# A change to a kernel

A Trainium2 kernel in Tile for eight cores. Each change is traced through the code before it is run; then its result is given, and at the end why.

## The reference

~~~python
import jax
import jax.numpy as jnp
from jax import lax
import numpy as np
D_MODEL = 2048
BATCH = 1
SEQ = 256
DEPTH = 1
GRID_W = 64
CTX_LEN = 256
HEAD_DIM = 128
N_Q_HEADS = 16
N_KV_HEADS = 4
Q_PER_KV = N_Q_HEADS // N_KV_HEADS
ATTN_WIDTH = N_Q_HEADS * HEAD_DIM
KV_WIDTH = N_KV_HEADS * HEAD_DIM
N_FOURIER_GROUPS = 4
FOURIER_GROUP_DIM = 256
FOURIER_WIDTH = N_FOURIER_GROUPS * FOURIER_GROUP_DIM
N_BRANCHES = 2
Q_END = ATTN_WIDTH
K_END = Q_END + KV_WIDTH
V_END = K_END + KV_WIDTH
F_END = V_END + FOURIER_WIDTH
IN_WIDTH = F_END + N_BRANCHES * D_MODEL
D_FF = 4 * D_MODEL
N_MOD = 6
Q_BLOCK = 128
ROPE_THETA = 10000.0
ROPE_AXIS_PAIRS = HEAD_DIM // 4
EPS = 1e-6
kernel_name = 'hybrid_gqa_fnet_adaln_prefix_block'
def rmsnorm(x, g):
    xf = x.astype(jnp.float32)
    xf = xf * lax.rsqrt(jnp.mean(xf * xf, axis=-1, keepdims=True) + EPS)
    return (xf * g.astype(jnp.float32)).astype(x.dtype)
def modulate(h, shift, scale):
    return h * (1 + scale) + shift
def axial_rope_tables(rows):
    inv = 1.0 / (ROPE_THETA ** (jnp.arange(ROPE_AXIS_PAIRS, dtype=jnp.float32) / ROPE_AXIS_PAIRS))
    row_ang = jnp.arange(rows, dtype=jnp.float32)[:, None] * inv
    col_ang = jnp.arange(GRID_W, dtype=jnp.float32)[:, None] * inv
    ang = jnp.concatenate([
        jnp.broadcast_to(row_ang[:, None, :], (rows, GRID_W, ROPE_AXIS_PAIRS)),
        jnp.broadcast_to(col_ang[None, :, :], (rows, GRID_W, ROPE_AXIS_PAIRS))], axis=-1)
    ang = ang.reshape(rows * GRID_W, 2 * ROPE_AXIS_PAIRS)
    return jnp.cos(ang), jnp.sin(ang)
def apply_rope(x, cos, sin):
    xf = x.astype(jnp.float32).reshape(x.shape[:-1] + (HEAD_DIM // 2, 2))
    x1, x2 = xf[..., 0], xf[..., 1]
    c = cos[None, :, None, :]
    s = sin[None, :, None, :]
    out = jnp.stack([x1 * c - x2 * s, x1 * s + x2 * c], axis=-1)
    return out.reshape(x.shape).astype(x.dtype)
def heads(t, n_heads):
    return t.reshape(t.shape[0], t.shape[1], n_heads, HEAD_DIM)
def block_attention(q, k, v):
    b, n = q.shape[0], q.shape[1]
    nblk = n // Q_BLOCK
    qb = q.reshape(b, nblk, Q_BLOCK, N_KV_HEADS, Q_PER_KV, HEAD_DIM).transpose(1, 0, 2, 3, 4, 5)
    scale = HEAD_DIM ** -0.5
    def one_block(q_blk):
        s = jnp.einsum('bqhgd,bkhd->bhgqk', q_blk, k).astype(jnp.float32) * scale
        p = jax.nn.softmax(s, axis=-1).astype(v.dtype)
        return jnp.einsum('bhgqk,bkhd->bqhgd', p, v)
    o = lax.map(one_block, qb)
    return o.transpose(1, 0, 2, 3, 4, 5).reshape(b, n, ATTN_WIDTH)
def fourier_mix(u):
    b, n = u.shape[0], u.shape[1]
    ug = u.astype(jnp.float32).reshape(b, n, N_FOURIER_GROUPS, FOURIER_GROUP_DIM)
    f = jnp.fft.fft2(ug, axes=(1, 3), norm='ortho').real
    return f.reshape(b, n, FOURIER_WIDTH).astype(u.dtype)
def merge_branches(attn_o, four_in, gate_logits, w_attn_o, w_fourier, w_out):
    a = attn_o @ w_attn_o
    f = fourier_mix(four_in) @ w_fourier
    g_a, g_f = jnp.split(gate_logits, N_BRANCHES, axis=-1)
    return (jax.nn.sigmoid(g_a) * a + jax.nn.sigmoid(g_f) * f) @ w_out
def sq_relu_mlp(h, w1, w2):
    return jnp.square(jax.nn.relu(h @ w1)) @ w2
def setup_float32(seed: int = 0) -> dict:
    key = jax.random.key(0)
    ks = jax.random.split(key, 17)
    def nrm(k, shape, scale):
        return jax.random.normal(k, shape, dtype=jnp.float32) * scale
    return {
        'x': nrm(ks[0], (BATCH, SEQ, D_MODEL), 1.0),
        'c': nrm(ks[1], (BATCH, D_MODEL), 1.0),
        'ctx': nrm(ks[2], (BATCH, CTX_LEN, D_MODEL), 1.0),
        'c_ctx': nrm(ks[3], (D_MODEL,), 1.0),
        'w_ada': nrm(ks[4], (DEPTH, D_MODEL, N_MOD * D_MODEL), 0.5 * D_MODEL ** -0.5),
        'b_ada': nrm(ks[5], (DEPTH, N_MOD * D_MODEL), 0.02),
        'norm1_g': 1.0 + nrm(ks[6], (DEPTH, D_MODEL), 0.02),
        'w_in': nrm(ks[7], (DEPTH, D_MODEL, IN_WIDTH), D_MODEL ** -0.5),
        'q_norm_g': 1.0 + nrm(ks[8], (DEPTH, HEAD_DIM), 0.02),
        'k_norm_g': 1.0 + nrm(ks[9], (DEPTH, HEAD_DIM), 0.02),
        'w_attn_o': nrm(ks[10], (DEPTH, ATTN_WIDTH, D_MODEL), ATTN_WIDTH ** -0.5),
        'w_fourier': nrm(ks[11], (DEPTH, FOURIER_WIDTH, D_MODEL), FOURIER_WIDTH ** -0.5),
        'w_out': nrm(ks[12], (DEPTH, D_MODEL, D_MODEL), D_MODEL ** -0.5),
        'norm2_g': 1.0 + nrm(ks[13], (DEPTH, D_MODEL), 0.02),
        'w1': nrm(ks[14], (DEPTH, D_MODEL, D_FF), D_MODEL ** -0.5),
        'w2': nrm(ks[15], (DEPTH, D_FF, D_MODEL), D_FF ** -0.5),
        'final_norm_g': 1.0 + nrm(ks[16], (D_MODEL,), 0.02),
    }
def reference_float32(x, c, ctx, c_ctx, w_ada, b_ada, norm1_g, w_in, q_norm_g, k_norm_g,
              w_attn_o, w_fourier, w_out, norm2_g, w1, w2, final_norm_g):
    n_lat = x.shape[1]
    ROWS = n_lat // GRID_W
    cos, sin = axial_rope_tables(ROWS)
    xc = ctx
    for l in range(DEPTH):
        need_ctx_out = l < DEPTH - 1
        w_in_l = w_in[l]
        mod = jax.nn.silu(c) @ w_ada[l] + b_ada[l]
        mod_c = jax.nn.silu(c_ctx) @ w_ada[l] + b_ada[l]
        sh1, sc1, g1, sh2, sc2, g2 = jnp.split(mod[:, None, :], N_MOD, axis=-1)
        csh1, csc1, cg1, csh2, csc2, cg2 = jnp.split(mod_c, N_MOD, axis=-1)
        h = modulate(rmsnorm(x, norm1_g[l]), sh1, sc1)
        hc = modulate(rmsnorm(xc, norm1_g[l]), csh1, csc1)
        p = h @ w_in_l
        q = apply_rope(rmsnorm(heads(p[..., :Q_END], N_Q_HEADS), q_norm_g[l]), cos, sin)
        k = apply_rope(rmsnorm(heads(p[..., Q_END:K_END], N_KV_HEADS), k_norm_g[l]), cos, sin)
        v = heads(p[..., K_END:V_END], N_KV_HEADS)
        kc = rmsnorm(heads(hc @ w_in_l[:, Q_END:K_END], N_KV_HEADS), k_norm_g[l])
        vc = heads(hc @ w_in_l[:, K_END:V_END], N_KV_HEADS)
        k_all = jnp.concatenate([k, kc], axis=1)
        v_all = jnp.concatenate([v, vc], axis=1)
        o = block_attention(q, k_all, v_all)
        y = merge_branches(o, p[..., V_END:F_END], p[..., F_END:], w_attn_o[l], w_fourier[l], w_out[l])
        if need_ctx_out:
            qc = rmsnorm(heads(hc @ w_in_l[:, :Q_END], N_Q_HEADS), q_norm_g[l])
            pcr = hc @ w_in_l[:, V_END:]
            oc = block_attention(qc, kc, vc)
            yc = merge_branches(oc, pcr[..., :FOURIER_WIDTH], pcr[..., FOURIER_WIDTH:],
                                w_attn_o[l], w_fourier[l], w_out[l])
            xc = xc + cg1 * yc
            hc2 = modulate(rmsnorm(xc, norm2_g[l]), csh2, csc2)
            xc = xc + cg2 * sq_relu_mlp(hc2, w1[l], w2[l])
        x = x + g1 * y
        h2 = modulate(rmsnorm(x, norm2_g[l]), sh2, sc2)
        x = x + g2 * sq_relu_mlp(h2, w1[l], w2[l])
    return rmsnorm(x, final_norm_g)
_drawn_inputs = setup_float32
def setup_float32(seed=0):
    import zlib
    import numpy as np
    out = dict(_drawn_inputs(seed))
    spreads = {}
    factors = {'ctx': 6.324,
     'norm1_g': 8.0,
     'q_norm_g': 8.0,
     'k_norm_g': 8.0,
     'norm2_g': 5.904,
     'final_norm_g': 2.914}
    for name, (base, spread) in spreads.items():
        noise = np.random.default_rng([zlib.crc32(name.encode()), seed]).standard_normal(out[name].shape)
        drawn = base * np.exp(spread * noise) if base else spread * noise
        out[name] = jnp.asarray(drawn.astype(out[name].dtype))
    for name, factor in factors.items():
        out[name] = (out[name] * factor).astype(out[name].dtype)
    return out
def setup_inputs():
    return {k: jnp.asarray(v).astype(jnp.bfloat16) for k, v in setup_float32(0).items()}
def reference(**inputs):
    out = reference_float32(**{k: v.astype(jnp.float32) for k, v in inputs.items()})
    return jax.tree.map(lambda v: v.astype(jnp.bfloat16), out)
~~~

## The kernel

This version passes the check below. Parts that the changes do not touch are left out, as marked.

~~~python
import numpy as np
import concourse.bass as bass
from concourse import mybir
from concourse.libnrt import PhysicalAddress, get_dma_mask_from_physical, logical_to_physical_core_id
AX = ("core_a", "core_b", "hbm")
BF = mybir.dt.bfloat16
F16 = mybir.dt.float16
F32 = mybir.dt.float32
ACTF = mybir.ActivationFunctionType
OP = mybir.AluOpType
EPS = 1e-6
def input_shard_spec():
    return {
        "x": (None, None, AX),
        "ctx": (None, None, AX),
        "norm1_g": (None, AX),
        "norm2_g": (None, AX),
        "final_norm_g": (AX,),
        "w_attn_o": (None, None, AX),
        "w_fourier": (None, None, AX),
        "w_out": (None, None, AX),
        "w1": (None, None, AX),
        "w2": (None, AX, None),
    }
def _tables():
    p = np.arange(128)
    ident = np.eye(128)
    perm = np.zeros((128, 128))
    for i in range(64):
        perm[2 * i + 1, 2 * i] = -1.0
        perm[2 * i, 2 * i + 1] = 1.0
    inv = 1.0 / (10000.0 ** (np.arange(32) / 32.0))
    t = np.arange(256)
    ang = np.concatenate([(t // 64)[:, None] * inv, (t % 64)[:, None] * inv], axis=1)
    cos = np.repeat(np.cos(ang), 2, axis=1).T
    sin = np.repeat(np.sin(ang), 2, axis=1).T
    th = 2.0 * np.pi * ((t[:, None] * t[None, :]) % 256) / 256.0
    C, S = np.cos(th) / 16.0, np.sin(th) / 16.0
    seq = np.concatenate([C, S], axis=1).reshape(2, 128, 512).transpose(1, 0, 2).reshape(128, 1024)
    ch = np.concatenate([C, -S], axis=1).reshape(2, 128, 512).transpose(1, 0, 2).reshape(128, 1024)
    a = np.concatenate([ident, perm], axis=1).astype(np.float16)
    ex = np.zeros((128, 2, 3))
    ex[:, 0] = [-0.5, 1.0, 0.0]
    ex[:, 1] = [0.0, 0.0, 1.0]
    through = np.concatenate([np.ones((128, 256)), np.zeros((128, 256))], axis=1)
    b = np.concatenate([cos, sin, cos, sin, through], axis=1).astype(np.float16)
    return a, ex.reshape(128, 6).astype(np.float32), b, seq.astype(np.float16), ch.astype(np.float16)
def _target(arm, r):
    ph = logical_to_physical_core_id(arm.logical - arm.logical % 8 + r, arm.node_id_4)
    pa = PhysicalAddress.from_phys(ph, node_id=arm.node_id_4)
    return dict(pid=pa.pnc, routing_id=pa.rid, dma_engine_mask=get_dma_mask_from_physical(int(arm) % 128, ph))
def kernel(tc, ins, outs):
    nc = tc.nc
    G = [list(range(8))]
    ET = mybir.EngineType
    SYNC = mybir.DependencyInfo(mybir.DependencyClass.Sync, mybir.DependencyReason.DATA)
    pid = nc.sync.partition_id()
    out = outs[0]
    ta, tex, tb, tseq, tch = [nc.inline_tensor(t, name=f"tab{i}") for i, t in enumerate(_tables())]
    def kt(ap):
        return ap.rearrange("(t p) c -> p t c", p=128)
    def after(inst, *others):
        for o in others:
            tc.add_manual_dep(inst.ins, o.ins.name, SYNC, reason="pace")
        return inst
    with (
        tc.sbuf_pool(name="sb", bufs=1) as sb,
        tc.sbuf_pool(name="wk", bufs=2) as wk,
        tc.psum_pool(name="ps", bufs=8) as psp,
        tc.manual_schedule(engines={ET.PE, ET.SP, ET.Pool, ET.DVE, ET.Activation}),
    ):
        eps_t = sb.tile([128, 1], F32, name="eps_t")
        nc.vector.memset(eps_t[:], EPS)
        one_t = sb.tile([128, 1], F32, name="one_t")
        nc.vector.memset(one_t[:], 1.0)
        ones = sb.tile([128, 128], BF, name="ones")
        nc.vector.memset(ones[:], 1.0 / 128)
        one8 = sb.tile([8, 128], BF, name="one8")
        nc.vector.memset(one8[:], 1.0)
        def power(dst, src, scale, ex, tmp, n=128):
            nc.scalar.activation(out=tmp, in_=src, func=ACTF.Ln, scale=scale, bias=eps_t[0:n])
            nc.scalar.activation(out=dst, in_=tmp, func=ACTF.Exp, scale=ex)
        def ps():
            return psp.tile([128, 512], F32, name="ps")
        mm = nc.tensor.matmul
        buf = lambda shape, dt, name, tag=None: sb.tile(shape, dt, name=name, **({"tag": tag} if tag else {}))
        xs = buf([128, 4, 256], BF, "xs")
        cst = buf([128, 256], F16, "cst")
        ident, perm = cst[:, 0:128], cst[:, 128:256]
# ... lines 90 to 102 left out
        col = pid * 256
        def load_ada1(s, h, *dep):
            after(nc.sync.dma_start(
                out=wada1[:, 8 * h:8 * h + 8, 256 * s:256 * s + 256],
                in_=kt(wada[1024 * h:1024 * h + 1024, s, bass.ds(col, 256)]),
            ), *dep)
# ... lines 109 to 114 left out
        par = pid % 2
# ... lines 116 to 127 left out
        h2_o = [buf([128, 256], BF, f"h2_o{j}") for j in range(2)]
        h2_a = [o_b[:, 2048 * j:2048 * j + 2048].bitcast(BF).rearrange("p (r f) -> p r f", r=8) for j in range(2)]
        sq2_o, sq2_a = buf([1, 256], BF, "sq2_o"), buf([8, 256], BF, "sq2_a")
        pt_v = [hx_a[:, 2048 * t:2048 * t + 2048].bitcast(BF).rearrange("p (r f) -> p r f", r=8) for t in range(2)]
        fin_o = buf([128, 2, 258], BF, "fin_o")
        nc.vector.memset(fin_o[:], 0.0)
        nc.vector.memset(hc_a[:, 4096:4128], 0.0)
        fin_v = hc_a[:].bitcast(BF).rearrange("p (t r f) -> p t r f", r=8, t=2)
        shared = [ssq_a, hx_a, hc_a, kv_a, fp_a, f_a, o_b, *m_a, sq2_a]
        with tc.collective(replica_groups=G, shared_outs=[t[:] for t in shared], sems=17) as cc:
            sems = list(cc.sems)
            ap = lambda t: t if isinstance(t, bass.AP) else t[:]
            def gather(dst, src, pat, how="repeat"):
                sem = sems.pop(0)
                dst, src = ap(dst), ap(src)
                inc = cc.remote_dma_broadcast_einops(dst, src, remote_sem=sem, **{how: pat})
                cc.wait_inc(sem, inc, acquire=[dst])
            def pair(moves):
                sem = sems.pop(0)
                n = 0
                for arm in tc.SwitchCoreId([ET.Pool]):
                    r = arm.logical % 8
                    xfers = []
                    for dst, own, mate in moves(r % 2):
                        for src, to, half in ((mate, r ^ 1, 0x00FF), (own, r, 0xFF00)):
                            t = _target(arm, to)
                            xfers.append(bass.RemoteDMATransfer(
                                src=src, dsts=[bass.Dst(dst, rid=t["routing_id"], pnc=t["pid"], write_sem=sem.sem)],
                                dma_engine_mask=t["dma_engine_mask"] & half))
                    n = 8 * len(xfers)
                    cc.remote_dma_fused(xfers)
                cc.wait_inc(sem, n, acquire=[m[0] for c in range(2) for m in moves(c)])
            sq4 = []
            for t in range(4):
                junk = wk.tile([128, 256], BF, name="junk", tag="h256")
                if t < 2:
                    sq4.append(nc.scalar.activation(out=junk[:], in_=xs[:, t, :], func=ACTF.Square, accum_out=ssq_o[:, t:t + 1]))
                else:
                    sq4.append(nc.vector.tensor_tensor_reduce(out=junk[:], in0=xs[:, t, :], in1=xs[:, t, :], op0=OP.mult, op1=OP.add,
                                                              scale=1.0, scalar=0.0, accum_out=ssq_o[:, t:t + 1]))
            load_ada1(1, 0, *sq4)
            load_ada1(1, 1)
            wq = buf([128, 16, 256], BF, "wq", "tB")
            nc.sync.dma_start(out=wq[:, 0:8, :], in_=kt(win[0:1024, bass.ds(col, 256)]))
            rope = buf([128, 512], F16, "rope")
            nc.sync.dma_start(out=rope[:], in_=tb[:, 0:512])
            ropekv = buf([128, 512], F16, "ropekv")
            nc.sync.dma_start(out=ropekv[:], in_=tb[:, bass.ds(par * 512 + 512, 512)])
            kvx = buf([128, 3], F32, "kvx")
            nc.sync.dma_start(out=kvx[:], in_=tex[:, bass.ds(par * 3, 3)])
            nc.sync.dma_start(out=rowsn[2:4], in_=r128(ins["norm2_g"][0]))
            nc.sync.dma_start(out=rowsn[4:6], in_=r128(ins["final_norm_g"]))
            nc.sync.dma_start(out=rowsn[6:7], in_=r128(ins["q_norm_g"][0]))
            nc.sync.dma_start(out=rowsn[7:8], in_=r128(ins["k_norm_g"][0]))
            gather(ssq_a, ssq_o, "R p f -> S p R f")
            rp = ps()
            mm(rp[:, 0:32], lhsT=rows[:], rhs=ident[0:32, 0:32], start=True, stop=True)
            vec = buf([128, 52], F32, "vec")
            nc.vector.tensor_copy(vec[:, 0:32], rp[:, 0:32])
            th = buf([128, 32], F32, "th")
            nc.scalar.activation(out=th[:], in_=vec[:, 0:32], func=ACTF.Exp, scale=-1.0)
            nc.vector.tensor_scalar(out=th[:], in0=th[:], scalar1=1.0, scalar2=None, op0=OP.add)
            nc.vector.reciprocal(out=th[:], in_=th[:])
# ... lines 191 to 199 left out
            mp = ps()
            def mod1_part(s, h):
                for i in (2 * s, 2 * s + 1):
                    for k in range(8 * h, 8 * h + 8):
                        mm(mp[:, 2 * i:2 * i + 2], lhsT=wada1[:, k, 128 * i:128 * i + 128], rhs=sil[:, k, :],
                           start=(i == 0 and k == 0), stop=(k == 15), skip_group_check=True)
# ... lines 206 to 236 left out
            for i in range(2):
                nc.vector.scalar_tensor_tensor(out=g1s[:, i, :], in0=mod1[:, 2:4, i], scalar=1.0, in1=n1g, op0=OP.add, op1=OP.mult)
            def modulated(s, ho, *dep):
                a = nc.vector.tensor_scalar(out=ho[:, 0, :], in0=xh[s][0][:, 0:256], scalar1=g1s[:, s, 0:1], scalar2=mod1[:, 0, s:s + 1],
                                            op0=OP.mult, op1=OP.add)
                b = nc.scalar.activation(out=ho[:, 1, :], in_=xh[s][1][:, 0:256], func=ACTF.Identity,
                                         scale=g1s[:, s, 1:2], bias=mod1[:, 1, s:s + 1])
                return [after(a, *dep), after(b, *dep)]
# ... lines 245 to 253 left out
            for _ in range(10):
                mm(warm[:], lhsT=ident, rhs=wq[:, 0:2, :].rearrange("p a b -> p (a b)"), start=True, stop=True)
            rp3 = ps()
            mm(rp3[:, 0:8], lhsT=rowsn[:], rhs=ident[0:8, 0:8], start=True, stop=True)
            nc.vector.tensor_copy(vec[:, 34:40], rp3[:, 2:8])
            cosg = buf([128, 2, 256], F16, "cosg")
            pmg = buf([128, 2, 128], F16, "pmg")
            kvg = buf([128, 1], F32, "kvg")
            nc.vector.scalar_tensor_tensor(out=kvg[:], in0=kg, scalar=kvx[:, 1:2], in1=kvx[:, 2:3], op0=OP.mult, op1=OP.add)
            tabs = ((qg, rope), (kvg[:], ropekv))
            for i, (g, tab) in enumerate(tabs):
                nc.vector.tensor_scalar(out=cosg[:, i, :], in0=tab[:, 0:256], scalar1=g, scalar2=None, op0=OP.mult)
                nc.vector.tensor_scalar(out=pmg[:, i, :], in0=perm, scalar1=g, scalar2=None, op0=OP.mult)
            def norm_sq(p, n):
                sq = wk.tile([128, 512], BF, name="sq", tag="h512", bufs=6)
                nc.scalar.activation(out=sq[:, 0:n], in_=p, func=ACTF.Square)
                return sq
            def norm_rs(sq, n, ex=-0.5):
                sp = ps()
                mm(sp[:, 0:n], lhsT=ones[:], rhs=sq[:, 0:n], start=True, stop=True)
                rs = wk.tile([128, 512], F32, name="rs", tag="f512")
                power(rs[:, 0:n], sp[:, 0:n], 1.0, ex, rs[:, 0:n])
                return rs
            def norm_qn(p, rs, n):
                qn = wk.tile([128, 512], F16, name="qn", tag="h512", bufs=6)
                nc.vector.tensor_tensor(out=qn[:, 0:n], in0=p, in1=rs[:, 0:n], op=OP.mult)
                return qn
            def norm_rope(qn, n, gi, dst):
                rp_ = ps()
                mm(rp_[:, 0:n], lhsT=pmg[:, gi, :], rhs=qn[:, 0:n], start=True, stop=True)
                t1 = wk.tile([128, 512], F16, name="t1", tag="h512", bufs=6)
                t2 = wk.tile([128, 512], F16, name="t2", tag="h512", bufs=6)
                for a in range(0, n, 256):
                    nc.vector.tensor_tensor(out=t1[:, a:a + 256], in0=qn[:, a:a + 256], in1=cosg[:, gi, :], op=OP.mult)
                    nc.vector.tensor_tensor(out=t2[:, a:a + 256], in0=rp_[:, a:a + 256], in1=tabs[gi][1][:, 256:512], op=OP.mult)
                nc.vector.tensor_tensor(out=dst, in0=t1[:, 0:n], in1=t2[:, 0:n], op=OP.add)
# ... lines 290 to 292 left out
            for h in range(2):
                for j in range(2):
                    for k in range(8 * h, 8 * h + 8):
                        qmm.append(mm(qp[:, 256 * j:256 * j + 256], lhsT=wq[:, k, 128 * j:128 * j + 128], rhs=hx(k),
                                   start=(k == 0 and j == 0), stop=(k == 15), skip_group_check=True))
            hcdone = modulated(1, hc_o, qmm[0])
            gather(hc_v, hc_o, "R p j f -> S p R j f")
            after(nc.sync.dma_start(out=wkvu[:, :, 128:256], in_=kt(win[:, bass.ds(pid * 128 + 3072, 128)])), *hcdone)
            dseq = buf([128, 2, 512], F16, "dseq")
            nc.sync.dma_start(out=dseq[:], in_=tseq[:, :].rearrange("p (a b) -> p a b", a=2))
            q_sq = norm_sq(qp[:], 512)
            def kv_proj(src):
                p = ps()
                for k in range(16):
                    mm(p[:, 0:256], lhsT=wkvu[:, k, 0:128], rhs=src(k), start=(k == 0), stop=(k == 15))
                return p
            kp = kv_proj(hx)
            k_sq = norm_sq(kp[:, 0:256], 256)
            q_rs = norm_rs(q_sq, 512)
            q_qn = norm_qn(qp[:], q_rs, 512)
            kcp = kv_proj(hc)
            k_rs = norm_rs(k_sq, 256, kvx[:, 0:1])
            kc_sq = norm_sq(kcp[:, 0:256], 256)
            k_qn = norm_qn(kp[:, 0:256], k_rs, 256)
            kc_rs = norm_rs(kc_sq, 256, kvx[:, 0:1])
            norm_rope(k_qn, 256, 1, kv_o[:, 0, :])
            kvdone = nc.vector.scalar_tensor_tensor(out=kv_o[:, 1, :], in0=kcp[:, 0:256], scalar=kvg[:], in1=kc_rs[:, 0:256],
                                                    op0=OP.mult, op1=OP.mult)
            pair(lambda c: [(kv_a[:, c, :, :], kv_o[:], kv_o[:])])
            kT = kv_a[:, 0, :, :].rearrange("p a b -> p (a b)")
            dch = buf([128, 512], F16, "dch")
            nc.sync.dma_start(out=dch[:], in_=tch[:, bass.ds(par * 512, 512)])
            wg = buf([128, 16, 512], BF, "wg", "tD")
            def load_wg(i, h, *dep):
                after(nc.sync.dma_start(out=wg[:, 8 * h:8 * h + 8, 256 * i:256 * i + 256],
                                        in_=kt(win[1024 * h:1024 * h + 1024, bass.ds(col + 4096 + 2048 * i, 256)])), *dep)
            load_wg(0, 0)
            load_wg(0, 1, kvdone)
            load_wg(1, 0)
            load_wg(1, 1)
            wf = buf([128, 8, 256], BF, "wf")
            nc.sync.dma_start(out=wf[:], in_=kt(ins["w_fourier"][0]))
            U = buf([128, 2, 128], F16, "U")
            up = ps()
            for t in range(2):
                for k in range(16):
                    mm(up[:, 128 * t:128 * t + 128], lhsT=hx(k)[:, 128 * t:128 * t + 128], rhs=wkvu[:, k, 128:256],
                       start=(k == 0), stop=(k == 15))
            norm_rope(q_qn, 512, 0, qT[:].rearrange("p a b -> p (a b)"))
            nc.scalar.copy(out=U[:].rearrange("p a b -> p (a b)"), in_=up[:, 0:256])
            abp = ps()
            for t in range(2):
                mm(abp[:], lhsT=U[:, t, :], rhs=dseq[:, t, :], start=(t == 0), stop=(t == 1))
            ab = buf([128, 512], F16, "ab")
            nc.scalar.copy(out=ab[:], in_=abp[:])
            V = buf([128, 4, 128], F16, "V")
            gt = buf([128, 2, 512], F32, "gt")
            gps = [None, None]
            def gate_part(i, h):
                if h == 0:
                    gps[i] = ps()
                for j in range(2):
                    for k in range(8 * h, 8 * h + 8):
                        mm(gps[i][:, 256 * j:256 * j + 256], lhsT=wg[:, k, 256 * i + 128 * j:256 * i + 128 * j + 128], rhs=hx(k),
                           start=(h == 0 and j == 0 and k == 0), stop=(k == 15), skip_group_check=True)
            def sigmoid(i):
                ge = gt[:, i, :]
                nc.vector.tensor_scalar(out=ge, in0=gps[i][:], scalar1=-80.0, scalar2=None, op0=OP.max)
                nc.scalar.activation(out=ge, in_=ge, func=ACTF.Exp, scale=-1.0)
                nc.scalar.activation(out=ge, in_=ge, func=ACTF.Ln, bias=one_t[:])
                nc.scalar.activation(out=ge, in_=ge, func=ACTF.Exp, scale=-1.0)
            sc = 128.0 ** -0.5
            P, mx, dgs, sps, tps = {}, {}, {}, {}, {}
            PT = [wk.tile([128, 4, 256], F16, name="PT") for _ in range(2)]
# ... lines 367 to 378 left out
            for i in range(4):
                mx[i] = wk.tile([128, 4], F32, name="mx", tag="mx", bufs=4)
                nc.vector.reduce_max(out=mx[i][:, 0:1], in_=sps[i][:], axis=mybir.AxisListType.X)
                nc.vector.tensor_scalar(out=mx[i][:, 1:2], in0=mx[i][:, 0:1], scalar1=-sc, scalar2=None, op0=OP.mult)
                P[i] = wk.tile([128, 512], F16, name="P", tag="P", bufs=4)
# ... lines 384 to 390 left out
            for i in range(4):
                nc.vector.reciprocal(out=mx[i][:, 3:4], in_=mx[i][:, 2:3])
                dgs[i] = wk.tile([128, 128], F16, name="dgs", tag="dgs", bufs=4)
# ... lines 394 to 414 left out
            wada2 = {}
            def load_ada(s, *dep):
                wada2[s] = buf([128, 16, 256], BF, f"wada2_{s}", f"tada{4 if s == 5 else s}")
                for h in range(2):
                    load_ada_half(s, h, *(dep if h == 0 else ()))
            def load_ada_half(s, h, *dep):
                after(nc.sync.dma_start(out=wada2[s][:, 8 * h:8 * h + 8, :], in_=kt(wada[1024 * h:1024 * h + 1024, s, bass.ds(col, 256)])), *dep)
            load_ada(2)
# ... lines 423 to 431 left out
            w1 = lambda k, n: w1t[k % 2, k // 8][:, (k // 2) % 4, 128 * n:128 * n + 128]
            w1src = ins["w1"][0].rearrange("(r j p) c -> p j r c", j=2, p=128)
            def load_w1(j, h, *dep):
                if (j, h) == (0, 0):
                    w1t[0, 0] = buf([128, 4, 1024], BF, "w1a")[:]
                elif (j, h) == (0, 1):
                    t = buf([128, 8, 1024], BF, "w1b", "tD")
                    w1t[0, 1], w1t[1, 0] = t[:, 0:4, :], t[:, 4:8, :]
                elif (j, h) == (1, 1):
                    w1t[1, 1] = buf([128, 4, 1024], BF, "w1d", "tada2")[:]
                load_w1c(j, h, 0, *dep)
                if (j, h) != (0, 0):
                    load_w1c(j, h, 1)
            def load_w1c(j, h, c, *dep):
                after(nc.sync.dma_start(out=w1t[j, h][:, 2 * c:2 * c + 2, :], in_=w1src[:, j, 4 * h + 2 * c:4 * h + 2 * c + 2, :]), *dep)
            mf = wk.tile([128, 512], F32, name="mf", tag="f512")
            nc.vector.tensor_tensor(out=mf[:], in0=gt[:, 1, :], in1=pf[:], op=OP.mult)
            pa = [ps() for _ in range(2)]
            for hd in range(2):
# ... lines 451 to 454 left out
            for j in range(2):
                ma = wk.tile([128, 256], F32, name="ma", tag="f256", bufs=3)
                nc.vector.tensor_tensor(out=ma[:], in0=gt[:, 0, 256 * j:256 * j + 256], in1=pa[j][:, 0:256], op=OP.mult)
                mdone = nc.vector.tensor_tensor(out=m_o[j][:], in0=ma[:], in1=mf[:, 256 * j:256 * j + 256], op=OP.add)
                gather(m_a[j], m_o[j], "R p f -> S p R f")
            load_ada(4, mdone)
            wada2[3] = buf([128, 16, 256], BF, "wada2_3", "tada3")
            load_ada_half(3, 0)
            mod2 = buf([128, 6, 2], F32, "mod2")
            def mod_part(s):
                p = ps()
                for j in range(2):
                    for k in range(16):
                        mm(p[:, j:j + 1], lhsT=wada2[s][:, k, 128 * j:128 * j + 128], rhs=sil[:, k, 0:1],
                           start=(k == 0), stop=(k == 15))
                nc.vector.tensor_tensor(out=mod2[:, s, :], in0=p[:, 0:2], in1=b_v[:, s, :], op=OP.add)
            mod_part(2)
            x1 = buf([128, 2, 256], F32, "x1")
            yp = [ps() for _ in range(2)]
            for h in range(2):
# ... lines 475 to 479 left out
            for j in range(2):
                nc.vector.scalar_tensor_tensor(out=x1[:, j, :], in0=yp[j][:, 0:256], scalar=mod2[:, 2, j:j + 1], in1=xT[:, j, :],
                                               op0=OP.mult, op1=OP.add)
                s2.append(wk.tile([128, 256], BF, name="s2", tag="h256"))
                s2done = nc.scalar.activation(out=s2[j][:], in_=x1[:, j, :], func=ACTF.Square)
            load_ada_half(3, 1, s2done)
            load_w1(0, 0)
            sqp = ps()
            for j in range(2):
                mm(sqp[0:1, 0:256], lhsT=ones[:, 0:1], rhs=s2[j][:], start=(j == 0), stop=(j == 1))
            nc.scalar.copy(out=sq2_o[:], in_=sqp[0:1, 0:256])
            gather(sq2_a, sq2_o, "R p f -> S (R p) f")
            mod_part(4)
            g2s = buf([128, 2], F32, "g2s")
            nc.vector.scalar_tensor_tensor(out=g2s[:], in0=mod2[:, 4, :], scalar=1.0, in1=n2g, op0=OP.add, op1=OP.mult)
            stp = ps()
            mm(stp[:, 0:256], lhsT=one8[:], rhs=sq2_a[:], start=True, stop=True)
            rv = wk.tile([128, 256], F32, name="rv", tag="f256", bufs=3)
            power(rv[:], stp[:, 0:256], 1.0 / 16, -0.5, rv[:])
            hg = [wk.tile([128, 256], F32, name="hg", tag="f256", bufs=3) for _ in range(2)]
            for j in range(2):
                nc.vector.scalar_tensor_tensor(out=hg[j][:], in0=x1[:, j, :], scalar=g2s[:, j:j + 1], in1=rv[:], op0=OP.mult, op1=OP.mult)
            mod_part(3)
            for j in range(2):
                h2done = nc.vector.tensor_scalar(out=h2_o[j][:], in0=hg[j][:], scalar1=mod2[:, 3, j:j + 1], scalar2=None, op0=OP.add)
                gather(h2_a[j], h2_o[j], "R p f -> S p R f")
            load_w1c(0, 0, 1, h2done)
            load_w1(0, 1)
            load_w1(1, 0)
            load_w1(1, 1)
            w2t = [buf([128, 8, 512], BF, "w2b", "tB")[:], buf([128, 8, 512], BF, "w2c", "tC")[:]]
            w2A = buf([128, 16, 512], BF, "w2a", "tA")
            w2t += [w2A[:, 0:8], w2A[:, 8:16]]
            w2 = lambda k, d: w2t[d // 512][:, k, d % 512:d % 512 + 128]
            for c in range(4):
                nc.sync.dma_start(out=w2t[c], in_=kt(ins["w2"][0, :, 512 * c:512 * c + 512]))
            load_ada(5)
            zp = [ps() for _ in range(4)]
            z = lambda n: zp[n // 2][:, 256 * (n % 2):256 * (n % 2) + 256]
            for c in range(4):
                for n in range(8):
                    for R in (2 * c, 2 * c + 1):
                        mm(z(n), lhsT=w1(2 * R, n), rhs=h2_a[0][:, R, :],
                           start=(R == 0 and n % 2 == 0), stop=False, skip_group_check=True)
            act = buf([128, 8, 256], BF, "act")
            for n in range(8):
                for R in range(8):
                    mm(z(n), lhsT=w1(2 * R + 1, n), rhs=h2_a[1][:, R, :], start=False, stop=(R == 7), skip_group_check=True)
                if n % 2:
                    q = n // 2
                    zr = wk.tile([128, 512], F32, name="zr", tag="f512")
                    nc.scalar.activation(out=zr[:], in_=zp[q][:], func=ACTF.Relu)
                    nc.vector.tensor_tensor(out=act[:, 2 * q:2 * q + 2, :].rearrange("p a b -> p (a b)"), in0=zr[:], in1=zr[:], op=OP.mult)
            fgd = buf([128, 2, 128], BF, "fgd")
            for j in range(2):
                nc.vector.tensor_scalar(out=fgd[:, j, :], in0=ident, scalar1=fg[:, j:j + 1], scalar2=None, op0=OP.mult)
            pt_o = [buf([128, 8, 256], BF, f"pt_o{t}", "tE" if t else "tada3") for t in range(2)]
            ot = [buf([128, 8, 256], BF, f"ot{t}", "tF" if t else "tada2") for t in range(2)]
            tok = lambda t: slice(128 * t, 128 * t + 128)
            def product(t, S):
                p = ps()
                for j in range(2):
                    for k in range(8):
                        mm(p[:, 128 * j:128 * j + 128], lhsT=w2(k, 256 * S + 128 * j), rhs=act[:, k, tok(t)], start=(k == 0), stop=(k == 7))
                (nc.scalar.copy if S % 2 else nc.vector.tensor_copy)(out=pt_o[t][:, S, :], in_=p[:, 0:256])
            x2, fsq = {}, {}
            def reduce(t):
                p = ps()
                for j in range(2):
                    for R in range(8):
                        mm(p[:, 128 * j:128 * j + 128], lhsT=ident, rhs=pt_v[t][:, R, 128 * j:128 * j + 128], start=(R == 0), stop=(R == 7))
                x2[t] = wk.tile([128, 2, 128], BF, name="x2", tag="h256")
                for j in range(2):
                    nc.vector.scalar_tensor_tensor(out=x2[t][:, j, :], in0=p[:, 128 * j:128 * j + 128], scalar=mod2[:, 5, j:j + 1], in1=x1[:, j, tok(t)],
                                                   op0=OP.mult, op1=OP.add)
                fsq[t] = wk.tile([128, 2, 128], BF, name="fsq", tag="fsq")
                nc.scalar.activation(out=fsq[t][:], in_=x2[t][:], func=ACTF.Square)
            def send_final(t):
                fp = ps()
                for j in range(2):
                    mm(fp[:, 128 * j:128 * j + 128], lhsT=x2[t][:, j, :], rhs=fgd[:, j, :], start=True, stop=True)
                sp = ps()
                for j in range(2):
                    mm(sp[:, 0:1], lhsT=fsq[t][:, j, :], rhs=ones[:, 0:1], start=(j == 0), stop=(j == 1))
                nc.vector.tensor_copy(fin_o[:, t, 0:256], fp[:, 0:256])
                nc.scalar.copy(out=fin_o[:, t, 256:257], in_=sp[:, 0:1])
                sem = sems.pop(0)
                for arm in tc.SwitchCoreId([ET.Pool]):
                    r = arm.logical % 8
                    to = _target(arm, 0)
                    assert to["dma_engine_mask"].bit_count() == (16 if r < 4 else 8)
                    cc.remote_dma(fin_v[:, t, r, :], fin_o[:, t, :], remote_sem=sem, **to)
                    if r == 0:
                        cc.wait_inc(sem, 96, acquire=[fin_v[:, t, :, :]])
            def store(t):
                fs = wk.tile([128, 1], F32, name="fs", tag="fs")
                nc.vector.tensor_reduce(out=fs[:], in_=fin_v[:, t, :, 256], axis=mybir.AxisListType.X, op=OP.add)
                nc.vector.tensor_scalar(out=fs[:], in0=fs[:], scalar1=0.0, scalar2=None, op0=OP.max)
                power(fs[:], fs[:], 1.0 / 16, -0.5, fs[:])
                nc.vector.tensor_scalar(out=ot[t][:], in0=fin_v[:, t, :, 0:256], scalar1=fs[:], scalar2=None, op0=OP.mult)
                nc.sync.dma_start(out=out[0, tok(t), :], in_=ot[t][:].rearrange("p r f -> p (r f)"))
            for S in range(8):
                product(0, S)
            gather(pt_v[0], pt_o[0], "R p S f -> S p R f", how="rearrange")
            for S in range(8):
                product(1, S)
                if S == 3:
                    mod_part(5)
                    reduce(0)
                if S == 5:
                    send_final(0)
            gather(pt_v[1], pt_o[1], "R p S f -> S p R f", how="rearrange")
            store(0)
            reduce(1)
            send_final(1)
            store(1)
~~~

## The check

Each version is built for the chip and then run in the instruction-level simulator with its race detector on. The run must end, and the outputs must be finite and agree with the reference within bounds. A version can fail by a data race, a semaphore race, a deadlock, NaN or inf, wrong values, a read of memory that it has not written, or a refusal by the build. The simulator fills memory that was never written with NaN and refuses most reads of bytes that still belong to an earlier tile. Tile gives a tile its slot at its first write; tiles of one tag take their slots in the order in which the code first writes them, while other ready work may be reordered; a deadlock over slots is found when the kernel is built.

## Change 1, to the kernel above

~~~diff
--- before.py
+++ after.py
@@ -36,15 +36,13 @@
     sin = np.repeat(np.sin(ang), 2, axis=1).T
     th = 2.0 * np.pi * ((t[:, None] * t[None, :]) % 256) / 256.0
     C, S = np.cos(th) / 16.0, np.sin(th) / 16.0
-    seq = np.concatenate([C, S], axis=1).reshape(2, 128, 512).transpose(1, 0, 2).reshape(128, 1024)
-    ch = np.concatenate([C, -S], axis=1).reshape(2, 128, 512).transpose(1, 0, 2).reshape(128, 1024)
+    seq = np.concatenate([C, S], axis=1)[0:128]
     a = np.concatenate([ident, perm], axis=1).astype(np.float16)
-    ex = np.zeros((128, 2, 3))
-    ex[:, 0] = [-0.5, 1.0, 0.0]
-    ex[:, 1] = [0.0, 0.0, 1.0]
-    through = np.concatenate([np.ones((128, 256)), np.zeros((128, 256))], axis=1)
-    b = np.concatenate([cos, sin, cos, sin, through], axis=1).astype(np.float16)
-    return a, ex.reshape(128, 6).astype(np.float32), b, seq.astype(np.float16), ch.astype(np.float16)
+    ex = np.zeros((128, 2, 4))
+    ex[:, 0] = [-0.5, 1.0, 0.0, 1.0]
+    ex[:, 1] = [0.0, 0.0, 1.0, -1.0]
+    b = np.concatenate([cos, sin], axis=1).astype(np.float16)
+    return a, ex.reshape(128, 8).astype(np.float32), b, seq.astype(np.float16)
 def _target(arm, r):
     ph = logical_to_physical_core_id(arm.logical - arm.logical % 8 + r, arm.node_id_4)
     pa = PhysicalAddress.from_phys(ph, node_id=arm.node_id_4)
@@ -56,7 +54,7 @@
     SYNC = mybir.DependencyInfo(mybir.DependencyClass.Sync, mybir.DependencyReason.DATA)
     pid = nc.sync.partition_id()
     out = outs[0]
-    ta, tex, tb, tseq, tch = [nc.inline_tensor(t, name=f"tab{i}") for i, t in enumerate(_tables())]
+    ta, tex, tb, tseq = [nc.inline_tensor(t, name=f"tab{i}") for i, t in enumerate(_tables())]
     def kt(ap):
         return ap.rearrange("(t p) c -> p t c", p=128)
     def after(inst, *others):
@@ -170,11 +168,9 @@
             wq = buf([128, 16, 256], BF, "wq", "tB")
             nc.sync.dma_start(out=wq[:, 0:8, :], in_=kt(win[0:1024, bass.ds(col, 256)]))
             rope = buf([128, 512], F16, "rope")
-            nc.sync.dma_start(out=rope[:], in_=tb[:, 0:512])
-            ropekv = buf([128, 512], F16, "ropekv")
-            nc.sync.dma_start(out=ropekv[:], in_=tb[:, bass.ds(par * 512 + 512, 512)])
-            kvx = buf([128, 3], F32, "kvx")
-            nc.sync.dma_start(out=kvx[:], in_=tex[:, bass.ds(par * 3, 3)])
+            nc.sync.dma_start(out=rope[:], in_=tb[:, :])
+            kvx = buf([128, 4], F32, "kvx")
+            nc.sync.dma_start(out=kvx[:], in_=tex[:, bass.ds(par * 4, 4)])
             nc.sync.dma_start(out=rowsn[2:4], in_=r128(ins["norm2_g"][0]))
             nc.sync.dma_start(out=rowsn[4:6], in_=r128(ins["final_norm_g"]))
             nc.sync.dma_start(out=rowsn[6:7], in_=r128(ins["q_norm_g"][0]))
@@ -260,6 +256,9 @@
             pmg = buf([128, 2, 128], F16, "pmg")
             kvg = buf([128, 1], F32, "kvg")
             nc.vector.scalar_tensor_tensor(out=kvg[:], in0=kg, scalar=kvx[:, 1:2], in1=kvx[:, 2:3], op0=OP.mult, op1=OP.add)
+            ropekv = buf([128, 512], F16, "ropekv")
+            nc.vector.tensor_scalar(out=ropekv[:, 0:256], in0=rope[:, 0:256], scalar1=kvx[:, 1:2], scalar2=kvx[:, 2:3], op0=OP.mult, op1=OP.add)
+            nc.vector.tensor_scalar(out=ropekv[:, 256:512], in0=rope[:, 256:512], scalar1=kvx[:, 1:2], scalar2=None, op0=OP.mult)
             tabs = ((qg, rope), (kvg[:], ropekv))
             for i, (g, tab) in enumerate(tabs):
                 nc.vector.tensor_scalar(out=cosg[:, i, :], in0=tab[:, 0:256], scalar1=g, scalar2=None, op0=OP.mult)
@@ -299,7 +298,7 @@
             gather(hc_v, hc_o, "R p j f -> S p R j f")
             after(nc.sync.dma_start(out=wkvu[:, :, 128:256], in_=kt(win[:, bass.ds(pid * 128 + 3072, 128)])), *hcdone)
             dseq = buf([128, 2, 512], F16, "dseq")
-            nc.sync.dma_start(out=dseq[:], in_=tseq[:, :].rearrange("p (a b) -> p a b", a=2))
+            nc.sync.dma_start(out=dseq[:, 0, :], in_=tseq[:, :])
             q_sq = norm_sq(qp[:], 512)
             def kv_proj(src):
                 p = ps()
@@ -320,8 +319,6 @@
                                                     op0=OP.mult, op1=OP.mult)
             pair(lambda c: [(kv_a[:, c, :, :], kv_o[:], kv_o[:])])
             kT = kv_a[:, 0, :, :].rearrange("p a b -> p (a b)")
-            dch = buf([128, 512], F16, "dch")
-            nc.sync.dma_start(out=dch[:], in_=tch[:, bass.ds(par * 512, 512)])
             wg = buf([128, 16, 512], BF, "wg", "tD")
             def load_wg(i, h, *dep):
                 after(nc.sync.dma_start(out=wg[:, 8 * h:8 * h + 8, 256 * i:256 * i + 256],
@@ -338,6 +335,13 @@
                 for k in range(16):
                     mm(up[:, 128 * t:128 * t + 128], lhsT=hx(k)[:, 128 * t:128 * t + 128], rhs=wkvu[:, k, 128:256],
                        start=(k == 0), stop=(k == 15))
+            nc.vector.tensor_copy(dseq[:, 1, 0:512:2], dseq[:, 0, 0:512:2])
+            nc.vector.tensor_scalar(out=dseq[:, 1, 1:512:2], in0=dseq[:, 0, 1:512:2], scalar1=-1.0, scalar2=None, op0=OP.mult)
+            dch = buf([128, 512], F16, "dch")
+            for a, sg in ((0, 1.0), (256, -1.0)):
+                nc.vector.tensor_scalar(out=dch[:, a:a + 256:2], in0=dseq[:, 0, a:a + 256:2], scalar1=sg, scalar2=None, op0=OP.mult)
+                nc.vector.tensor_scalar(out=dch[:, a + 1:a + 256:2], in0=dseq[:, 0, a + 1:a + 256:2], scalar1=kvx[:, 3:4], scalar2=sg,
+                                        op0=OP.mult, op1=OP.mult)
             norm_rope(q_qn, 512, 0, qT[:].rearrange("p a b -> p (a b)"))
             nc.scalar.copy(out=U[:].rearrange("p a b -> p (a b)"), in_=up[:, 0:256])
             abp = ps()
@@ -440,8 +444,7 @@
                 elif (j, h) == (1, 1):
                     w1t[1, 1] = buf([128, 4, 1024], BF, "w1d", "tada2")[:]
                 load_w1c(j, h, 0, *dep)
-                if (j, h) != (0, 0):
-                    load_w1c(j, h, 1)
+                load_w1c(j, h, 1)
             def load_w1c(j, h, c, *dep):
                 after(nc.sync.dma_start(out=w1t[j, h][:, 2 * c:2 * c + 2, :], in_=w1src[:, j, 4 * h + 2 * c:4 * h + 2 * c + 2, :]), *dep)
             mf = wk.tile([128, 512], F32, name="mf", tag="f512")
@@ -460,6 +463,7 @@
             load_ada(4, mdone)
             wada2[3] = buf([128, 16, 256], BF, "wada2_3", "tada3")
             load_ada_half(3, 0)
+            load_ada_half(3, 1)
             mod2 = buf([128, 6, 2], F32, "mod2")
             def mod_part(s):
                 p = ps()
@@ -482,7 +486,6 @@
                                                op0=OP.mult, op1=OP.add)
                 s2.append(wk.tile([128, 256], BF, name="s2", tag="h256"))
                 s2done = nc.scalar.activation(out=s2[j][:], in_=x1[:, j, :], func=ACTF.Square)
-            load_ada_half(3, 1, s2done)
             load_w1(0, 0)
             sqp = ps()
             for j in range(2):
@@ -496,15 +499,13 @@
             mm(stp[:, 0:256], lhsT=one8[:], rhs=sq2_a[:], start=True, stop=True)
             rv = wk.tile([128, 256], F32, name="rv", tag="f256", bufs=3)
             power(rv[:], stp[:, 0:256], 1.0 / 16, -0.5, rv[:])
-            hg = [wk.tile([128, 256], F32, name="hg", tag="f256", bufs=3) for _ in range(2)]
-            for j in range(2):
-                nc.vector.scalar_tensor_tensor(out=hg[j][:], in0=x1[:, j, :], scalar=g2s[:, j:j + 1], in1=rv[:], op0=OP.mult, op1=OP.mult)
             mod_part(3)
             for j in range(2):
-                h2done = nc.vector.tensor_scalar(out=h2_o[j][:], in0=hg[j][:], scalar1=mod2[:, 3, j:j + 1], scalar2=None, op0=OP.add)
+                hg = wk.tile([128, 256], F32, name="hg", tag="f256", bufs=3)
+                nc.vector.scalar_tensor_tensor(out=hg[:], in0=x1[:, j, :], scalar=g2s[:, j:j + 1], in1=rv[:], op0=OP.mult, op1=OP.mult)
+                h2done = nc.vector.tensor_scalar(out=h2_o[j][:], in0=hg[:], scalar1=mod2[:, 3, j:j + 1], scalar2=None, op0=OP.add)
                 gather(h2_a[j], h2_o[j], "R p f -> S p R f")
-            load_w1c(0, 0, 1, h2done)
-            load_w1(0, 1)
+            load_w1(0, 1, h2done)
             load_w1(1, 0)
             load_w1(1, 1)
             w2t = [buf([128, 8, 512], BF, "w2b", "tB")[:], buf([128, 8, 512], BF, "w2c", "tC")[:]]
@@ -523,7 +524,10 @@
                            start=(R == 0 and n % 2 == 0), stop=False, skip_group_check=True)
             act = buf([128, 8, 256], BF, "act")
             for n in range(8):
-                for R in range(8):
+                for R in range(4):
+                    mm(z(n), lhsT=w1(2 * R + 1, n), rhs=h2_a[1][:, R, :], start=False, stop=False, skip_group_check=True)
+            for n in range(8):
+                for R in range(4, 8):
                     mm(z(n), lhsT=w1(2 * R + 1, n), rhs=h2_a[1][:, R, :], start=False, stop=(R == 7), skip_group_check=True)
                 if n % 2:
                     q = n // 2
@@ -533,6 +537,15 @@
             fgd = buf([128, 2, 128], BF, "fgd")
             for j in range(2):
                 nc.vector.tensor_scalar(out=fgd[:, j, :], in0=ident, scalar1=fg[:, j:j + 1], scalar2=None, op0=OP.mult)
+            fgrow = buf([128, 256], F32, "fgrow")
+            fgp = ps()
+            for j in range(2):
+                mm(fgp[:, 128 * j:128 * j + 128], lhsT=ones[:], rhs=fgd[:, j, :], start=True, stop=True)
+            nc.vector.tensor_scalar(out=fgrow[:], in0=fgp[:, 0:256], scalar1=128.0, scalar2=None, op0=OP.mult)
+            x1h = buf([128, 2, 256], F16, "x1h")
+            nc.vector.tensor_copy(x1h[:], x1[:])
+            nc.vector.memset(fin_v[:, :, :, 256:258], 0.0)
+            g2d = buf([128, 2, 128], F16, "g2d")
             pt_o = [buf([128, 8, 256], BF, f"pt_o{t}", "tE" if t else "tada3") for t in range(2)]
             ot = [buf([128, 8, 256], BF, f"ot{t}", "tF" if t else "tada2") for t in range(2)]
             tok = lambda t: slice(128 * t, 128 * t + 128)
@@ -542,27 +555,17 @@
                     for k in range(8):
                         mm(p[:, 128 * j:128 * j + 128], lhsT=w2(k, 256 * S + 128 * j), rhs=act[:, k, tok(t)], start=(k == 0), stop=(k == 7))
                 (nc.scalar.copy if S % 2 else nc.vector.tensor_copy)(out=pt_o[t][:, S, :], in_=p[:, 0:256])
-            x2, fsq = {}, {}
-            def reduce(t):
+            def finish(t):
                 p = ps()
                 for j in range(2):
+                    c = slice(128 * j, 128 * j + 128)
+                    mm(p[:, c], lhsT=x1h[:, j, tok(t)], rhs=ident, start=True, stop=False)
                     for R in range(8):
-                        mm(p[:, 128 * j:128 * j + 128], lhsT=ident, rhs=pt_v[t][:, R, 128 * j:128 * j + 128], start=(R == 0), stop=(R == 7))
-                x2[t] = wk.tile([128, 2, 128], BF, name="x2", tag="h256")
-                for j in range(2):
-                    nc.vector.scalar_tensor_tensor(out=x2[t][:, j, :], in0=p[:, 128 * j:128 * j + 128], scalar=mod2[:, 5, j:j + 1], in1=x1[:, j, tok(t)],
-                                                   op0=OP.mult, op1=OP.add)
-                fsq[t] = wk.tile([128, 2, 128], BF, name="fsq", tag="fsq")
-                nc.scalar.activation(out=fsq[t][:], in_=x2[t][:], func=ACTF.Square)
-            def send_final(t):
-                fp = ps()
-                for j in range(2):
-                    mm(fp[:, 128 * j:128 * j + 128], lhsT=x2[t][:, j, :], rhs=fgd[:, j, :], start=True, stop=True)
-                sp = ps()
-                for j in range(2):
-                    mm(sp[:, 0:1], lhsT=fsq[t][:, j, :], rhs=ones[:, 0:1], start=(j == 0), stop=(j == 1))
-                nc.vector.tensor_copy(fin_o[:, t, 0:256], fp[:, 0:256])
-                nc.scalar.copy(out=fin_o[:, t, 256:257], in_=sp[:, 0:1])
+                        mm(p[:, c], lhsT=pt_v[t][:, R, c], rhs=g2d[:, j, :], start=False, stop=(R == 7))
+                nc.vector.tensor_tensor(out=fin_o[:, t, 0:256], in0=p[:, 0:256], in1=fgrow[:], op=OP.mult)
+                junk = wk.tile([128, 256], BF, name="junk2", tag="h256")
+                with nc.allow_low_precision(reason="the sum is rounded once, when it is stored"):
+                    nc.scalar.activation(out=junk[:], in_=p[:, 0:256], func=ACTF.Square, accum_out=fin_o[:, t, 256:257])
                 sem = sems.pop(0)
                 for arm in tc.SwitchCoreId([ET.Pool]):
                     r = arm.logical % 8
@@ -574,22 +577,23 @@
             def store(t):
                 fs = wk.tile([128, 1], F32, name="fs", tag="fs")
                 nc.vector.tensor_reduce(out=fs[:], in_=fin_v[:, t, :, 256], axis=mybir.AxisListType.X, op=OP.add)
-                nc.vector.tensor_scalar(out=fs[:], in0=fs[:], scalar1=0.0, scalar2=None, op0=OP.max)
-                power(fs[:], fs[:], 1.0 / 16, -0.5, fs[:])
-                nc.vector.tensor_scalar(out=ot[t][:], in0=fin_v[:, t, :, 0:256], scalar1=fs[:], scalar2=None, op0=OP.mult)
-                nc.sync.dma_start(out=out[0, tok(t), :], in_=ot[t][:].rearrange("p r f -> p (r f)"))
+                power(fs[:], fs[:], 1.0 / 2048, -0.5, fs[:])
+                for h in range(2):
+                    nc.vector.tensor_scalar(out=ot[t][:, 4 * h:4 * h + 4, :], in0=fin_v[:, t, 4 * h:4 * h + 4, 0:256], scalar1=fs[:], scalar2=None, op0=OP.mult)
+                    (nc.scalar if h else nc.sync).dma_start(out=out[0, tok(t), 1024 * h:1024 * h + 1024],
+                                                            in_=ot[t][:, 4 * h:4 * h + 4, :].rearrange("p r f -> p (r f)"))
             for S in range(8):
                 product(0, S)
             gather(pt_v[0], pt_o[0], "R p S f -> S p R f", how="rearrange")
             for S in range(8):
                 product(1, S)
+                if S == 2:
+                    mod_part(5)
+                    for j in range(2):
+                        nc.vector.tensor_scalar(out=g2d[:, j, :], in0=ident, scalar1=mod2[:, 5, j:j + 1], scalar2=None, op0=OP.mult)
                 if S == 3:
-                    mod_part(5)
-                    reduce(0)
-                if S == 5:
-                    send_final(0)
+                    finish(0)
             gather(pt_v[1], pt_o[1], "R p S f -> S p R f", how="rearrange")
             store(0)
-            reduce(1)
-            send_final(1)
+            finish(1)
             store(1)
~~~

### Trace

1. Hunks in order.
- Tables: `seq` keeps rows 0 to 127 (128x512), `ch` is gone, `ex` has 4 columns per parity, `b` is 512 wide.
- Loads: `rope` takes all of `tb`, `kvx` is [128,4], the `ropekv` DMA is gone.
- `ropekv` is built on the Vector engine after `kvg`.
- `dseq[:, 0, :]` alone is loaded; `dseq[:, 1, :]` and `dch` are computed after the `up` matmuls.
- `load_w1` always loads both halves; `load_ada_half(3, 1)` moves up; `h2done` now paces `load_w1(0, 1)`.
- `hg` (tag `f256`, 3 slots) moves into the loop.
- The second MLP pass splits into R 0-3 and R 4-7.
- New `fgrow`, `x1h`, `g2d`, and a memset of `fin_v[:, :, :, 256:258]`.
- `reduce` and `send_final` become `finish`; `store` loses its clamp and splits its DMA over two queues; `mod_part(5)` moves to S == 2.

2. Parity tables. `tex[:, bass.ds(par * 4, 4)]` reads columns 0-3 or 4-7 of 8. Column 0 is -0.5 or 0, as `norm_rs(..., kvx[:, 0:1])` needs. For par 0, `ropekv` is cos*1+0 and sin*1; for par 1, cos*0+1 and sin*0. That equals the old `cos, sin` and `through`. Both pointer scalars are float32. `ropekv` is written ahead of the loop over `tabs`, its first printed reader.

3. Does row block 1 of the sequence table follow from block 0? The entry for row 128+p, column t has angle 2π(pt/256 + t/2), so cos and sin both gain (-1)^t. Columns 256-511 hold S at t = column-256, with the same parity. `dseq[:, 1, 0:512:2]` copies 256 even columns; `1:512:2` negates 256 odd ones. All 512 are written before `mm(abp[:], ... rhs=dseq[:, t, :])`.

4. `dch` should equal rows par*128 onward of [C, -S]. Even columns get `sg`, 1 for a=0 and -1 for a=256. Odd ones get `kvx[:, 3:4]` times `sg`, with kvx 1 or -1. `a + 1:a + 256:2` at a=256 is 257..511, 128 elements, matching 256..510. Its readers lie in omitted lines after `V`, later in program order than these writes.

5. Weight loads. `w1a` has its own tag, so loading both halves early waits for no slot. `wada2[3]` is one tile; moving its second half only drops the pacing wait on `s2done`, which guarded no bytes. `load_w1(0, 1, h2done)` waits on a Vector instruction that needs `mod_part(3)`, whose weights were issued earlier on the same queue. There is no cycle.

6. `f256` slots: ma0, ma1, rv, then hg0 takes ma0's slot and hg1 takes ma1's. Both ma tiles were last read by the `m_o` adds, long before. rv keeps the third slot until hg1 has read it.

7. MLP split. The first pass (`h2_a[0]`) sets start only at R=0, n even. In the new halves every matmul has start=False, so each adds. Trip n=0: R 0-3, later R 4-7 with stop at 7; n=7 likewise. 4+4 = 8 rows, each once. `zp[q]` is read after odd n of the final half, when both halves of its bank are complete.

8. `fgrow`: the matmul of `ones` (1/128) with diagonal `fgd` gives fg[c]/128 on every partition; times 128 restores it. The second start=True (j=1) clears bits of the whole bank, yet j=0 is finished; the Trainium skill's PSUM page says bits are cleared and not data.

9. `finish` shapes. `pt_v[t][:, R, c]` is [channel, token], since `product` has `w2` stationary. As lhsT against diagonal `g2d[:, j, :]` it yields [token, channel] times g2. `mm(p[:, c], lhsT=x1h[:, j, tok(t)], rhs=ident, start=True)` transposes x1 into the same columns. So p is x + g2*mlp, transposed: the old `x2` before `fgd`. Mixed bfloat16 and float16 operands already occur in the old `lhsT=ident, rhs=pt_v`. j=0 closes its eight adds before j=1 starts, so no open group loses its bits.

10. Do the Vector multiply and the Scalar square collide on bank p? Both read it. Tile orders any two engines touching one bank of a tile, so they run one after the other. Outputs are columns 0:256 and 256 of `fin_o`, disjoint; column 257 stays at the first memset.

11. The accumulator output goes to a bfloat16 column, which a builder could object to; `with nc.allow_low_precision(...)` encloses that instruction. `junk2` uses tag `h256`, whose last printed users `s2` were read by the `sqp` matmuls long before. Scaling: old means used 1/128 and then 1/16; now a raw sum and 1/2048. Equal.

12. `g2d` is written at S == 2 right after `mod_part(5)`, ahead of `finish(0)` at S == 3. `wada2[5]` is issued before the MLP into `tada4`, free once `mod_part(4)` has read it.

13. Can the `fin_v` memset race with peers writing core 0? A peer sends `fin_o` only after `gather(pt_v[0], ...)` delivers core 0's `pt_o[0]`. Core 0's send waits for its Vector copies at S=0,2,4,6, which follow the memset on the Vector queue, strict FIFO by the Trainium skill's TensorE page. Earlier, the memset follows the reads of `hc` in `kv_proj`, tracked through the tile `hc_a`. The chain closes for t=0, and t=1 comes later.

14. Clamp removed: could Ln see a negative? Core 0 sums squares. Other cores never receive `fin_v`; their column 256 is zeroed, so Ln gets eps and the factor is about 1000. Columns 0:256 there hold old `hc` bytes seen as bfloat16. If these are 16-bit floats of modest size (the declaration is omitted), the product stays finite; the old clamp allowed the same factor.

15. Semaphores: `finish(0)` pops between the two `pt` gathers, as `send_final(0)` did; two pops in all. The wait of 96 is 4*16 + 4*8, per the printed assert. On core 0 it blocks only on peers' `finish(0)`, which needs no later send by core 0.

16. `store(0)` puts a DMA on the Scalar queue, which waits for the Vector scaling, itself fed by sends already made. `finish(1)` follows without a cycle. Halves 0:1024 and 1024:2048 are disjoint.

17. Space: added 1 KiB + 1 KiB + 512 B, removed `fsq` about 1 KiB. Growth is small, and the total cannot be formed.

18. Weighing: no fault was found. The riskiest new access is the `fin_v` memset against remote writes, closed by `gather(pt_v[0], pt_o[0], ...)` after the Vector copies. The next is the bfloat16 accumulator, enclosed by `allow_low_precision`. The forecast is a pass.

Verdict before the run: it passes the check (chance of passing: 83 in 100).

### Result

The version passed the check.

## Why change 1 passed

A near version produced NaN or inf:

~~~text
concourse.bass_interp.WorkerFailure: Worker process crashed during simulation: 5 (exit code 1), 7 (exit code 1)
Worker 5 raised bass_rust.NonfiniteError: fin_o_154 has 2 nan elements, 0.006056201550387597%
(The other workers' errors are in this exception's `raised`, and on stderr.)
~~~

From that version to this one:

~~~diff
--- before.py
+++ after.py
@@ -565,5 +565,6 @@
                 nc.vector.tensor_tensor(out=fin_o[:, t, 0:256], in0=p[:, 0:256], in1=fgrow[:], op=OP.mult)
                 junk = wk.tile([128, 256], BF, name="junk2", tag="h256")
-                nc.scalar.activation(out=junk[:], in_=p[:, 0:256], func=ACTF.Square, accum_out=fin_o[:, t, 256:258].bitcast(F32))
+                with nc.allow_low_precision(reason="the sum is rounded once, when it is stored"):
+                    nc.scalar.activation(out=junk[:], in_=p[:, 0:256], func=ACTF.Square, accum_out=fin_o[:, t, 256:257])
                 sem = sems.pop(0)
                 for arm in tc.SwitchCoreId([ET.Pool]):
@@ -576,5 +577,5 @@
             def store(t):
                 fs = wk.tile([128, 1], F32, name="fs", tag="fs")
-                nc.vector.tensor_reduce(out=fs[:], in_=fin_v[:, t, :, 256:258].bitcast(F32).rearrange("p r f -> p (r f)"), axis=mybir.AxisListType.X, op=OP.add)
+                nc.vector.tensor_reduce(out=fs[:], in_=fin_v[:, t, :, 256], axis=mybir.AxisListType.X, op=OP.add)
                 power(fs[:], fs[:], 1.0 / 2048, -0.5, fs[:])
                 for h in range(2):
~~~

The easiest place to break was the sum of squares that travels beside the scaled rows in `fin_o`, which is declared `buf([128, 2, 258], BF, "fin_o")`. The near version wrote it as `accum_out=fin_o[:, t, 256:258].bitcast(F32)`: one float32 spread over two bfloat16 columns. The low half of a float32 is arbitrary mantissa bits; read as bfloat16, some patterns have an all-ones exponent and a nonzero fraction, which is NaN.

The message fits: `fin_o_154 has 2 nan elements, 0.006056201550387597%`. The percentage is 2/33024, and 33024 = 128·258 is one half of the tile, `fin_o[:, t, :]`, which is what `cc.remote_dma` sends, counted in bfloat16 elements. The message names no columns, but of what is written to `fin_o` the two versions differ only in columns 256 and 257. The high half of a float32 sum reads as NaN or inf only where the sum is not finite or rounds to inf, and the version that stores the same sum as bfloat16 ran clean, so the two elements are low halves. That the values were checked for finiteness as bfloat16, the dtype of the view `fin_o[:, t, :]` through which the send reads them, follows from this count.

The passing version writes `accum_out=fin_o[:, t, 256:257]` as a genuine bfloat16 number and reads it back with `fin_v[:, t, :, 256]`, so each column holds a finite value; column 257 keeps the zero of `nc.vector.memset(fin_o[:], 0.0)`. The narrow accumulator is wrapped in `nc.allow_low_precision(...)`. Each partial sum is rounded once to bfloat16, then eight are summed into the float32 `fs`.

The trace in hindsight. The forecast was right. Step 11 decided the point: it picked out the bfloat16 accumulator column and the enclosing `allow_low_precision`, though it feared a builder objection rather than the bit patterns the near run showed; step 18 ranked it second, below the memset.

Step 17 holds: `fgrow`, `x1h` and `g2d` add 2.5 KiB per partition, the two slots of `fsq` give back 1 KiB, and the net is about 1.5 KiB. It leaves out only the 4 B of data by which `kvx` grows, which its slot, padded to 32 B, already holds.

Step 15 is false where it says of the wait of 96 that "On core 0 it blocks only on peers' `finish(0)`". `cc.wait_inc` as called here only announces the count and holds no engine; core 0's later reads and writes of `fin_v[:, t, :, :]` wait for it, and 16 of the 96 come from core 0's own send. The step's conclusion, that there is no cycle, still holds.

Steps 4 and 14 rested on left-out lines (the readers of `dch`, the declaration of `hc_a`). The pass settles for the simulator the doubts over the memset, the dropped clamp and the accumulator; on the chip, not run.

To carry over. When a float32 value is packed by bitcast into columns of a bfloat16 tile, check whether any instruction or DMA reads those columns through a bfloat16 view, because the low half can read as NaN; a value stored in the tile's own dtype avoids this.
